# A change to a kernel

A Trainium2 kernel in Tile. Each change is traced through the code before it is run; then its result is given, and at the end why.

## The inputs

From the reference program:

~~~python
D_MODEL = 2048
BATCH = 1
SEQ = 512
DEPTH = 1
HEAD_DIM = 64
MIX_WIDTH = D_MODEL
SWA_WIDTH = 3 * MIX_WIDTH // 8
SWA_HEADS = SWA_WIDTH // HEAD_DIM
SWA_KV_HEADS = SWA_HEADS // 3
SWA_GROUP = SWA_HEADS // SWA_KV_HEADS
WINDOW = 128
SWA_BLOCK = 128
REL_BUCKETS = 32
REL_MAX_DIST = 128
GLA_WIDTH = 3 * MIX_WIDTH // 8
GLA_HEADS = 4
GLA_DV = GLA_WIDTH // GLA_HEADS
GLA_DK = GLA_DV // 2
GLA_LOWRANK = 16
GLA_CHUNK = 64
GATE_NORMALIZER = 16.0
GATE_LOG_MIN = -1.0
SB_WIDTH = MIX_WIDTH - SWA_WIDTH - GLA_WIDTH
SB_HEADS = SB_WIDTH // HEAD_DIM
SB_BLOCK = 128
D_FF = 4 * D_MODEL
RMS_EPS = 1e-6
NEG_INF = -1e30
PROJ_SIZES = (
    SWA_WIDTH, SWA_KV_HEADS * HEAD_DIM, SWA_KV_HEADS * HEAD_DIM,
    GLA_HEADS * GLA_DK, GLA_HEADS * GLA_DK, GLA_WIDTH, GLA_WIDTH, GLA_LOWRANK,
    SB_WIDTH, SB_WIDTH, SB_WIDTH,
)
PROJ_WIDTH = sum(PROJ_SIZES)
kernel_name = 'hybrid_swa_gla_stickbreak_block'
_drawn_inputs = setup_inputs
def setup_inputs(seed: int = 0) -> dict:
    key = jax.random.key(seed)
    ks = jax.random.split(key, 15)
    f32 = jnp.float32
    def nrm(k, shape, scale):
        return jax.random.normal(k, shape, f32) * scale
    def gain(k, shape):
        return 1.0 + 0.05 * jax.random.normal(k, shape, f32)
    return {
        'x': nrm(ks[0], (BATCH, SEQ, D_MODEL), 1.0),
        'norm_mix': gain(ks[1], (DEPTH, D_MODEL)),
        'w_in': nrm(ks[2], (DEPTH, D_MODEL, PROJ_WIDTH), D_MODEL ** -0.5),
        'swa_sinks': nrm(ks[3], (DEPTH, SWA_HEADS), 0.5),
        'rel_bias': nrm(ks[4], (REL_BUCKETS, SWA_HEADS), 0.5),
        'gla_gate_w': nrm(ks[5], (DEPTH, GLA_LOWRANK, GLA_HEADS * GLA_DK), GLA_LOWRANK ** -0.5),
        'gla_gate_b': nrm(ks[6], (DEPTH, GLA_HEADS * GLA_DK), 0.1),
        'gla_norm': gain(ks[7], (DEPTH, GLA_DV)),
        'swa_out_norm': gain(ks[8], (DEPTH, SWA_WIDTH)),
        'sb_out_norm': gain(ks[9], (DEPTH, SB_WIDTH)),
        'w_out': nrm(ks[10], (DEPTH, MIX_WIDTH, D_MODEL), MIX_WIDTH ** -0.5),
        'norm_mlp': gain(ks[11], (DEPTH, D_MODEL)),
        'w_mlp_in': nrm(ks[12], (DEPTH, D_MODEL, D_FF), D_MODEL ** -0.5),
        'w_mlp_out': nrm(ks[13], (DEPTH, D_FF, D_MODEL), D_FF ** -0.5),
        'norm_final': gain(ks[14], (D_MODEL,)),
    }
def setup_inputs(seed=0):
    import zlib
    import numpy as np
    out = dict(_drawn_inputs(seed))
    spreads = {}
    factors = {'swa_sinks': 5.782,
     'gla_gate_b': 4.081,
     'gla_norm': 10.212,
     'sb_out_norm': 7.697,
     'swa_out_norm': 4.263,
     'norm_mlp': 2.99}
    for name, (base, spread) in spreads.items():
        noise = np.random.default_rng([zlib.crc32(name.encode()), seed]).standard_normal(out[name].shape)
        drawn = base * np.exp(spread * noise) if base else spread * noise
        out[name] = __import__('jax').numpy.asarray(drawn.astype(out[name].dtype))
    for name, factor in factors.items():
        out[name] = (out[name] * factor).astype(out[name].dtype)
    return out
~~~

## The kernel

This version passes the check below.

~~~python
import math
from contextlib import ExitStack, nullcontext
import numpy as np
import concourse.bass as bass
import concourse.tile as tile
from concourse import mybir
from concourse._compat import with_exitstack
F32 = mybir.dt.float32
F32R = mybir.dt.float32r
BF16 = mybir.dt.bfloat16
I32 = mybir.dt.int32
AF = mybir.ActivationFunctionType
ALU = mybir.AluOpType
AX = mybir.AxisListType
P = 128
SEQ = 512
NT = SEQ // P
DM = 2048
DFF = 8192
HD = 64
SWA_H = 12
SWA_KV = 4
GLA_H = 4
DK = 96
DV = 192
LR = 16
SB_H = 8
EPS = 1e-6
NEG = -1e30
O_AQ, O_AK, O_AV = 0, 768, 1024
O_BQ, O_BK, O_BV, O_BR, O_LR = 1280, 1664, 2048, 2816, 3584
O_CQ, O_CK, O_CV = 3600, 4112, 4624
def host_constants():
    f = np.float32
    c = np.zeros((P, 4 * P + 2), f)
    i = np.arange(P)
    same = (i[:, None] // 64) == (i[None, :] // 64)
    c[:, 0:P] = np.eye(P, dtype=f)
    c[:, P : 2 * P] = ((i[:, None] <= i[None, :]) & same).astype(f)
    c[:, 2 * P : 3 * P] = ((i[:, None] > i[None, :]) & same).astype(f)
    c[:, 3 * P] = i < 64
    c[:, 3 * P + 1] = i >= 64
    c[:, 3 * P + 2 :] = np.where(i[None, :] >= i[:, None], f(NEG), f(0))
    dist = 255 - np.arange(384)
    inside = (dist >= 0) & (dist < 128)
    d = np.clip(dist, 0, 127)
    ratio = np.log(np.maximum(d, 1).astype(f) / f(16)) / f(math.log(128 / 16))
    large = np.minimum(16 + (ratio * f(16)).astype(np.int32), 31)
    bucket = np.where(d < 16, d, large)
    oh = np.zeros((33, 384), f)
    oh[bucket[inside], np.nonzero(inside)[0]] = 1
    oh[32] = np.where(inside, f(0), f(NEG))
    return c, oh
@with_exitstack
def trunk(ctx, tc, x, norm_mix, w_in, sinks, rel_bias, gate_w, gate_b, gla_norm,
          swa_norm, sb_norm, w_out, norm_mlp, w1, w2, norm_final, hconst, honehot, out):
    nc = tc.nc
    V, S, G, T = nc.vector, nc.scalar, nc.gpsimd, nc.tensor
    S.preload_act_table_set("natural_log_exp_and_others")
    cst = ctx.enter_context(tc.tile_pool(name="cst", bufs=1))
    wp = ctx.enter_context(tc.tile_pool(name="wp", bufs=2))
    tp4 = ctx.enter_context(tc.tile_pool(name="tp4", bufs=4))
    sm = ctx.enter_context(tc.tile_pool(name="sm", bufs=4))
    dp = ctx.enter_context(tc.tile_pool(name="dp", bufs=1, space=bass.MemoryType.DRAM))
    pg = ctx.enter_context(tc.tile_pool(name="pg", bufs=4, space=bass.MemoryType.PSUM))
    pz = ctx.enter_context(tc.tile_pool(name="pz", bufs=4, space=bass.MemoryType.PSUM))
    def bcast(src, n, parts=P):
        return src.rearrange("(o n) -> o n", o=1).broadcast_to([parts, n])
    ident = cst.tile([P, P], F32, name="ident")
    nc.sync.dma_start(ident, hconst[:, 0:P])
    mhalf = cst.tile([P, 4], F32, name="mhalf")
    V.memset(mhalf, -0.5)
    def rsqrt_mean(ss, n, width):
        v = sm.tile([P, n], F32, tag=f"v{n}", name="v")
        V.tensor_scalar(out=v, in0=ss, scalar1=1.0 / width, scalar2=EPS, op0=ALU.mult, op1=ALU.add)
        r = sm.tile([P, n], F32, tag=f"r{n}", name="r")
        G.tensor_tensor(out=r, in0=v, in1=mhalf[:, :n], op=ALU.pow)
        return r
    def split_psum(ps_ap, hi_ap, lo_ap):
        S.activation(hi_ap, ps_ap, AF.Copy)
        V.tensor_tensor(out=lo_ap, in0=ps_ap, in1=hi_ap.bitcast(F32), op=ALU.subtract)
    def weights(segs, first=True):
        parts = []
        with tc.high_priority() if first else nullcontext():
            raw = wp.tile([P, 4, 512], F32, tag="raw", name="raw", bufs=2)
            c = 0
            for ap in segs:
                w = ap.shape[1]
                nc.sync.dma_start(raw[:, :, c : c + w], ap.rearrange("(k p) n -> p k n", p=P))
                c += w
            for half in range(2):
                part = raw[:, 2 * half : 2 * half + 2]
                hi = wp.tile([P, 2, 512], F32R, tag="whi", name="whi", bufs=3)
                lo = wp.tile([P, 2, 512], F32R, tag="wlo", name="wlo", bufs=3)
                S.activation(hi, part, AF.Copy)
                V.tensor_tensor(out=lo, in0=part, in1=hi.bitcast(F32), op=ALU.subtract)
                parts.append((hi, lo))
        return parts
    def products(ps, stat, mov, first, last):
        (sh, sl), (mh, ml) = stat, mov
        T.matmul(ps, lhsT=sh, rhs=mh, start=first, stop=False)
        T.matmul(ps, lhsT=sh, rhs=ml, start=False, stop=False)
        T.matmul(ps, lhsT=sl, rhs=mh, start=False, stop=last)
    def gemm_block(groups, acts, orient, evac, ahead=None):
        banks = []
        ng = len(groups)
        for gi, segs in enumerate(groups):
            wt = ahead(gi) if ahead else weights(segs)
            ah, al = acts[gi]
            for j in range(4):
                if gi == 0:
                    banks.append(pg.tile([P, 512], F32, tag="acc", name="acc"))
                js = slice(j * P, (j + 1) * P)
                for k in range(4):
                    wh, wl = wt[k // 2]
                    kk = k % 2
                    first = gi == 0 and k == 0
                    last = gi == ng - 1 and k == 3
                    if orient == "A":
                        products(banks[j], (ah[:, k, js], al[:, k, js]), (wh[:, kk], wl[:, kk]), first, last)
                    else:
                        products(banks[j], (wh[:, kk, js], wl[:, kk, js]), (ah[:, k], al[:, k]), first, last)
                if gi == ng - 1:
                    evac(j, banks[j])
    ph1 = ExitStack()
    hp = ph1.enter_context(tc.tile_pool(name="hp", bufs=4, side="right"))
    p0 = ph1.enter_context(tc.tile_pool(name="p0", bufs=1))
    ps = ph1.enter_context(tc.tile_pool(name="ps", bufs=1))
    p1 = ph1.enter_context(tc.tile_pool(name="p1", bufs=1))
    def new_h(name):
        return (hp.tile([P, 4, 512], F32R, tag="hh", name=name + "h"),
                hp.tile([P, 4, 512], F32R, tag="hl", name=name + "l"))
    def t4k(name, shape):
        return tp4.tile(list(shape), F32, tag="t", name=name)
    def sa(name, shape=(P, 512), dt=F32):
        return ps.tile(list(shape), dt, tag="sa", name=name, bufs=6)
    def sb(name, shape=(P, 384), dt=F32):
        return p0.tile(list(shape), dt, tag="sb", name=name, bufs=6)
    def own(tag, bufs, name, shape=(P, 512), dt=F32):
        pool = ps if tag in ("raw2", "qkh", "v", "bias") else p0 if tag in ("bqk", "bv", "ob") else p1
        return pool.tile(list(shape), dt, tag=tag, name=name, bufs=bufs)
    def raw2(name):
        return own("raw2", 3, name)
    def qkh(name, shape=(P, 512), dt=F32):
        return own("qkh", 6, name, shape, dt)
    def stage(name):
        return own("stage", 3, name)
    def values(name):
        return own("v", 2, name, (P, NT, HD))
    def junk():
        return tp4.tile([P, 512], BF16, tag="junk", name="junk", bufs=2)
    def kgroups(cols):
        return [[w_in[g * 512 : (g + 1) * 512, a:b] for a, b in cols] for g in range(4)]
    gT = cst.tile([P, 16], F32, name="gT")
    nc.sync.dma_start(gT, norm_mix)
    hT = [new_h(f"hT{q}") for q in range(4)]
    ssq = sm.tile([P, NT, 4], F32, tag="ssq", name="ssq")
    cv_groups = kgroups([(O_CV, O_CV + 512)])
    cv_weights = {}
    for q in range(4):
        xs = []
        for t in range(NT):
            xt = [raw2] * 3 + [qkh] * 6 + [stage] * 3 + [sa] * 4
            xt = xt[4 * q + t]("xt")
            nc.sync.dma_start(xt, x[t * P : (t + 1) * P, q * 512 : (q + 1) * 512])
            xs.append(xt)
        if q < 2:
            cv_weights[q] = weights(cv_groups[q], False)
        for a in range(4):
            tp = pz.tile([P, 512], F32, tag="z", name="tp")
            for t in range(NT):
                T.transpose(out=tp[:, t * P : (t + 1) * P], in_=xs[t][:, a * P : (a + 1) * P], identity=ident)
            g = gT[:, 4 * q + a : 4 * q + a + 1]
            S.activation(hT[q][0][:, a], tp, AF.Copy, scale=g)
            V.scalar_tensor_tensor(out=hT[q][1][:, a], in0=tp, scalar=g, in1=hT[q][0][:, a].bitcast(F32),
                                   op0=ALU.mult, op1=ALU.subtract)
        for t in range(NT):
            S.activation(junk(), xs[t], AF.Square, accum_out=ssq[:, t, q : q + 1])
    ss4 = sm.tile([P, NT], F32, tag="ss4", name="ss4")
    V.reduce_sum(ss4, ssq, axis=AX.X)
    rt = cst.tile([P, NT], F32, name="rt")
    V.tensor_copy(rt, rsqrt_mean(ss4, NT, DM))
    R = p1.tile([P, SEQ], F32, name="R")
    ones = p1.tile([P, P], F32, name="ones")
    V.memset(ones, 1.0)
    def spread_rows():
        rp_ = pz.tile([P, 512], F32, tag="z", name="rps")
        for t in range(NT):
            diag = sb("diag", (P, P))
            V.tensor_scalar_mul(diag, ident, rt[:, t : t + 1])
            T.matmul(rp_[:, t * P : (t + 1) * P], lhsT=ones, rhs=diag, start=True, stop=True)
        V.tensor_copy(R, rp_)
    dmix = {k: dp.tile([SEQ, w], F32, name=f"dmix{k}") for k, w in ((1536, 512), (0, 512), (512, 256), (768, 256), (1024, 512))}
    ev = [0]
    def scale_out(dst, src, scale):
        ev[0] += 1
        if ev[0] % 2:
            S.activation(dst, src, AF.Copy, scale=scale)
        else:
            V.tensor_scalar_mul(dst, src, scale)
    def copy_out(dst, src):
        ev[0] += 1
        if ev[0] % 2:
            S.copy(dst, src)
        else:
            V.tensor_copy(dst, src)
    def ev_rows(dst):
        def f(j, ps):
            tl = stage("rows")
            scale_out(tl, ps, rt[:, j : j + 1])
            nc.sync.dma_start(dst(j), tl)
        return f
    def ev_cols(dst):
        def f(j, ps):
            tl = stage("cols")
            V.tensor_tensor(out=tl, in0=ps, in1=R, op=ALU.mult)
            nc.sync.dma_start(dst[j], tl)
        return f
    def pipeline(items, stages, between=None):
        state = [dict() for _ in items]
        for step in range(len(items) + len(stages) - 1):
            if between and step in between:
                between[step]()
            for si in range(len(stages) - 1, -1, -1):
                k = step - si
                if 0 <= k < len(items):
                    stages[si](state[k], *items[k])
    QS = HD ** -0.5
    dcv = dp.tile([SEQ, 512], F32, name="dcv")
    dcq, dck = ([dp.tile([P, SEQ], F32, name=f"{n}{j}") for j in range(4)] for n in ("dcq", "dck"))
    def cv_ahead(gi):
        return cv_weights[gi] if gi in cv_weights else weights(cv_groups[gi])
    gemm_block(cv_groups, hT, "A", ev_rows(lambda j: dcv[j * P : (j + 1) * P]), cv_ahead)
    spread_rows()
    con = p1.tile([P, 2 * P + 2], F32, name="con")
    nc.sync.dma_start(con, hconst[:, P : 3 * P + 2])
    tri = con[:, 0:P]
    later = con[:, P : 2 * P]
    ind = con[:, 2 * P : 2 * P + 2]
    negf = sb("negf", (P, P))
    nc.sync.dma_start(negf, hconst[:, 3 * P + 2 :])
    identb = p0.tile([P, P], BF16, name="identb")
    negb = p0.tile([P, P], BF16, name="negb")
    V.tensor_copy(identb, ident)
    V.tensor_copy(negb, negf)
    sinkb = ps.tile([P, SWA_H], F32, name="sinkb")
    nc.sync.dma_start(sinkb, bcast(sinks, SWA_H))
    ggla = p1.tile([P, DV], F32, name="ggla")
    nc.sync.dma_start(ggla, bcast(gla_norm, DV))
    gw2 = p1.tile([33, 384], F32, name="gw2")
    nc.sync.dma_start(gw2[0:16], gate_w)
    nc.sync.dma_start(gw2[16:32], gate_w)
    nc.sync.dma_start(gw2[32:33], gate_b.rearrange("(o n) -> o n", o=1))
    rb = p1.tile([33, SWA_H], F32, name="rb")
    nc.sync.dma_start(rb[0:32], rel_bias)
    V.memset(rb[32:33], 1.0)
    oh = sa("oh", (33, 384))
    nc.sync.dma_start(oh, honehot)
    bps = pz.tile([P, 512], F32, tag="z", name="bps")
    T.matmul(bps[:SWA_H, :384], lhsT=rb, rhs=oh, start=True, stop=True)
    bv_sb = sa("bv_sb", (SWA_H, 384))
    V.tensor_copy(bv_sb, bps[:SWA_H, :384])
    bdram = dp.tile([SWA_H, P, 384], F32, name="bdram")
    nc.sync.dma_start(bdram, bv_sb.rearrange("h (o c) -> h o c", o=1).broadcast_to([SWA_H, P, 384]))
    gemm_block(kgroups([(O_CQ, O_CQ + 512)]), hT, "W", ev_cols(dcq))
    gemm_block(kgroups([(O_CK, O_CK + 512)]), hT, "W", ev_cols(dck))
    def twice(src):
        raw = raw2("raw2")
        for u in range(2):
            nc.sync.dma_start(raw[u * HD : (u + 1) * HD], src)
        return raw
    def split_q(raw):
        qh = qkh("qh", dt=F32R)
        S.activation(qh, raw, AF.Copy, scale=QS)
        hi = slice(HD, P)
        V.scalar_tensor_tensor(out=qh[hi], in0=raw[hi], scalar=QS, in1=qh[hi].bitcast(F32),
                               op0=ALU.mult, op1=ALU.subtract)
        return qh
    def split_k(raw):
        kh = qkh("kh", dt=F32R)
        kl = qkh("kl", (HD, 512), F32R)
        S.activation(kh, raw, AF.Copy)
        V.tensor_tensor(out=kl, in0=raw[:HD], in1=kh[:HD].bitcast(F32), op=ALU.subtract)
        return kh, kl
    def qk(z, qh, qs, k, ks, last=True):
        kh, kl = k
        T.matmul(z, lhsT=qh[:, qs], rhs=kh[:, ks], start=True, stop=False, skip_group_check=True)
        T.matmul(z, lhsT=qh[:HD, qs], rhs=kl[:, ks], start=False, stop=last, skip_group_check=True)
    hd, oC = {}, {}
    oc = [t4k("oc", (P, 2, 512)) for _ in range(2)]
    def sb_load(st, h, i):
        if i == 0:
            rows = slice(h % 2 * HD, h % 2 * HD + HD)
            v = values("cv")
            hd[h] = [twice(dcq[h // 2][rows]), twice(dck[h // 2][rows]), v]
            nc.sync.dma_start(v, dcv[:, h * HD : (h + 1) * HD].rearrange("(j p) d -> p j d", p=P))
    def sb_split(st, h, i):
        if i == 0:
            q, k, v = hd[h]
            hd[h] = split_q(q), split_k(k), v
    def sb_logits(st, h, i):
        n = (i + 1) * P
        m = max(n, 256)
        z = st["z"] = pz.tile([P, 512], F32, tag="z", name="z")
        qh, k, _ = hd[h]
        qk(z[:, :m], qh, slice(i * P, n), k, slice(0, m), False)
        T.matmul(z[:, i * P : n], lhsT=identb, rhs=negb, start=False, stop=True, skip_group_check=True)
        e = st["e"] = sa("e")
        S.activation(e[:, :n], z[:, :n], AF.Abs)
        S.activation(e[:, :n], e[:, :n], AF.Exp, scale=-1.0)
        S.activation(e[:, :n], e[:, :n], AF.Ln, bias=1.0)
    def sb_weights(st, h, i):
        n = (i + 1) * P
        z, e = st["z"], st["e"]
        V.scalar_tensor_tensor(out=e[:, :n], in0=z[:, :n], scalar=0.0, in1=e[:, :n], op0=ALU.max, op1=ALU.add)
        c = st["c"] = sa("c")
        rev = slice(n - 1, None, -1)
        V.tensor_tensor_scan(out=c[:, rev], data0=e[:, rev], data1=e[:, rev],
                             initial=0.0, op0=ALU.add, op1=ALU.bypass)
        V.tensor_tensor(out=c[:, :n], in0=z[:, :n], in1=c[:, :n], op=ALU.subtract)
        S.activation(c[:, :n], c[:, :n], AF.Exp)
    def sb_transpose(st, h, i):
        n = (i + 1) * P
        tp = pz.tile([P, 512], F32, tag="z", name="wtp")
        for j in range(i + 1):
            T.transpose(out=tp[:, j * P : (j + 1) * P], in_=st["c"][:, j * P : (j + 1) * P], identity=ident)
        wT = st["wT"] = sa("wT")
        copy_out(wT[:, :n], tp[:, :n])
    def sb_values(st, h, i):
        u = h % 2
        if i == 0 and u == 0:
            oC[h // 2] = pz.tile([P, 512], F32, tag="z", name="oC")
        o = oC[h // 2]
        c = i * P + u * HD
        for j in range(i + 1):
            T.matmul(o[:, c : c + HD], lhsT=st["wT"][:, j * P : (j + 1) * P], rhs=hd[h][2][:, j],
                     start=(i == 0 and u == 0 and j == 0), stop=(i == NT - 1 and u == 1 and j == i),
                     skip_group_check=True)
        if u == 1 and i == NT - 1:
            for a in range(2):
                copy_out(oc[a][:, :, h // 2 * P : (h // 2 + 1) * P],
                         o[:, a * 256 : (a + 1) * 256].rearrange("p (i c) -> p i c", i=2))
    pipeline([(h, i) for h in range(SB_H) for i in range(NT)],
             [sb_load, sb_split, sb_logits, sb_weights, sb_transpose, sb_values])
    gsb = sa("gsb")
    nc.sync.dma_start(gsb, bcast(sb_norm, 512))
    ss = sm.tile([P, NT], F32, tag="ss4", name="ss4")
    for i in range(NT):
        S.activation(junk(), oc[i // 2][:, i % 2], AF.Square, accum_out=ss[:, i : i + 1])
    r = rsqrt_mean(ss, NT, 512)
    for i in range(NT):
        o = oc[i // 2][:, i % 2]
        V.scalar_tensor_tensor(out=o, in0=o, scalar=r[:, i : i + 1], in1=gsb, op0=ALU.mult, op1=ALU.mult)
        nc.sync.dma_start(dmix[1536][i * P : (i + 1) * P], o)
    dsil = [dp.tile([P, 768], F32, name=f"dsil{t}") for t in range(NT)]
    dav = dp.tile([SEQ, 256], F32, name="dav")
    def silu_rows(j, ps, c0):
        n = ps.shape[1]
        b, e = own("bqk", 3, "br", (P, 384))[:, :n], own("bv", 3, "sil", (P, 384))[:, :n]
        V.tensor_scalar_mul(b, ps, rt[:, j : j + 1])
        S.activation(e, b, AF.Abs)
        S.activation(e, e, AF.Exp, scale=-1.0)
        S.activation(e, e, AF.Ln, bias=1.0)
        V.scalar_tensor_tensor(out=e, in0=b, scalar=0.0, in1=e, op0=ALU.min, op1=ALU.subtract)
        S.activation(e, e, AF.Exp)
        V.tensor_tensor(out=e, in0=b, in1=e, op=ALU.mult)
        nc.sync.dma_start(dsil[j][:, c0 : c0 + n], e)
    def ev_avr(j, ps):
        a = own("avst", 1, "av", (P, 256))
        S.activation(a, ps[:, :256], AF.Copy, scale=rt[:, j : j + 1])
        nc.sync.dma_start(dav[j * P : (j + 1) * P], a)
        silu_rows(j, ps[:, 256:], 0)
    gemm_block(kgroups([(O_AV, O_AV + 256), (O_BR, O_BR + 256)]), hT, "A", ev_avr)
    def ev_br(j, ps):
        for u in range(2):
            silu_rows(j, ps[:, u * 256 : (u + 1) * 256], 256 + u * 256)
    gemm_block(kgroups([(O_BR + 256, O_BR + 768)]), hT, "A", ev_br)
    lraw = sa("lraw", (P, 16, LR))
    nc.sync.dma_start(lraw, w_in[:, O_LR : O_LR + LR].rearrange("(k p) n -> p k n", p=P))
    lsp = sa("lsp", (P, 16, 2 * LR), F32R)
    S.activation(lsp[:, :, 0:LR], lraw, AF.Copy)
    V.tensor_tensor(out=lsp[:, :, LR:], in0=lraw, in1=lsp[:, :, 0:LR].bitcast(F32), op=ALU.subtract)
    lps = pz.tile([P, 512], F32, tag="z", name="lps")
    for k in range(16):
        ah, al = hT[k // 4]
        T.matmul(lps[: 2 * LR], lhsT=lsp[:, k], rhs=ah[:, k % 4], start=(k == 0), stop=False)
        T.matmul(lps[: 2 * LR], lhsT=lsp[:, k], rhs=al[:, k % 4], start=False, stop=(k == 15))
    blr = p1.tile([33, 512], F32, tag="blr", name="blr")
    V.memset(blr[32:33], 1.0)
    V.tensor_tensor(out=blr[0:32], in0=lps[0:32], in1=R[0:32], op=ALU.mult)
    dbc = [[dp.tile([P, 512], F32, name=f"dbc{i}{t}") for t in range(NT)] for i in range(3)]
    def b_block(i):
        gemm_block(kgroups([(O_BQ + i * 512, O_BQ + (i + 1) * 512)]), hT, "A", ev_rows(lambda j: dbc[i][j]))
    b_block(0)
    b_block(1)
    def b_rows(tag, name, t, c0):
        tl = own(tag, 3, name, (P, 384))
        a = 0
        while a < 384:
            i, c = divmod(c0 + a, 512)
            n = min(384 - a, 512 - c)
            nc.sync.dma_start(tl[:, a : a + n], dbc[i][t][:, c : c + n])
            a += n
        return tl
    trim = tri.bitcast(I32).rearrange("p (o q) -> p o q", o=1).broadcast_to([P, 4, P])
    gst = [None]
    def gl_load(st, t):
        st["bq"], st["bk"] = b_rows("bqk", "bq", t, 0), b_rows("bqk", "bk", t, 384)
    def gl_gates(st, t):
        ts = slice(t * P, (t + 1) * P)
        zp = pz.tile([P, 512], F32, tag="z", name="gate")
        T.matmul(zp[:, :384], lhsT=blr[:, ts], rhs=gw2, start=True, stop=True)
        g = sb("g")
        S.activation(g, zp[:, :384], AF.Abs)
        S.activation(g, g, AF.Exp, scale=-1.0)
        S.activation(g, g, AF.Ln, bias=1.0)
        V.scalar_tensor_tensor(out=g, in0=zp[:, :384], scalar=0.0, in1=g, op0=ALU.min, op1=ALU.subtract)
        V.tensor_scalar(out=g, in0=g, scalar1=1.0 / 16.0, scalar2=-1.0, op0=ALU.mult, op1=ALU.max)
        bp = pz.tile([P, 512], F32, tag="z", name="bcum")
        T.matmul(bp[:, :384], lhsT=tri, rhs=g, start=True, stop=True)
        qd, ki, ke = st["qd"], st["ki"], st["ke"] = sb("qd"), sb("ki"), sb("ke")
        S.activation(qd, bp[:, :384], AF.Exp)
        S.activation(ki, bp[:, :384], AF.Exp, scale=-1.0)
        V.scalar_tensor_tensor(out=qd, in0=st["bq"], scalar=DK ** -0.5, in1=qd, op0=ALU.mult, op1=ALU.mult)
        G.tensor_tensor(out=ki, in0=st["bk"], in1=ki, op=ALU.mult)
        lp = pz.tile([P, 512], F32, tag="z", name="blater")
        T.matmul(lp[:, :384], lhsT=later, rhs=g, start=True, stop=True)
        for h in range(GLA_H):
            T.matmul(lp[:DK, 384 + 2 * h : 386 + 2 * h], lhsT=g[:, h * DK : (h + 1) * DK], rhs=ind, start=True, stop=True)
        S.activation(ke, lp[:, :384], AF.Exp)
        dec = st["dec"] = sm.tile([P, 8], F32, tag="dec", name="dec")
        S.activation(dec[:DK], lp[:DK, 384:392], AF.Exp)
        G.tensor_tensor(out=ke, in0=st["bk"], in1=ke, op=ALU.mult)
    def gl_scores(st, t):
        if t:
            load_v(st, t)
        for nm in ("qd", "ki"):
            tp = pz.tile([P, 512], F32, tag="z", name="gtp")
            for h in range(GLA_H):
                T.transpose(out=tp[:DK, h * P : (h + 1) * P], in_=st[nm][:, h * DK : (h + 1) * DK], identity=ident)
            dT = st[nm + "T"] = t4k("dT", (P, 512))
            copy_out(dT[:DK], tp[:DK])
        sp = pz.tile([P, 512], F32, tag="z", name="sp")
        for h in range(GLA_H):
            hs = slice(h * P, (h + 1) * P)
            T.matmul(sp[:, hs], lhsT=st["kiT"][:DK, hs], rhs=st["qdT"][:DK, hs], start=True, stop=True)
        sc = st["sc"] = sa("sc")
        G.memset(sc, 0.0)
        V.copy_predicated(sc.rearrange("p (h q) -> p h q", q=P), trim, sp.rearrange("p (h q) -> p h q", q=P))
    def load_v(st, t):
        st["bv"] = b_rows("bv", "bva", t, 768), b_rows("bv", "bvb", t, 1152)
    def gl_values(st, t):
        if t == 0:
            load_v(st, t)
        prev = []
        ke, dec, qdT, sc = (st[n] for n in ("ke", "dec", "qdT", "sc"))
        for c in range(2):
            state = gst[0]
            prev.append(state)
            if t == NT - 1 and c == 1:
                break
            cs = slice(c * 64, c * 64 + 64)
            new = tp4.tile([DK, 768], F32, tag="t1", name="st", bufs=2)
            for pr, vt in enumerate(st["bv"]):
                dsp = pz.tile([P, 512], F32, tag="z", name="dsp")
                for u in range(2):
                    h = 2 * pr + u
                    us = slice(u * DV, (u + 1) * DV)
                    T.matmul(dsp[:DK, us], lhsT=ke[cs, h * DK : (h + 1) * DK], rhs=vt[cs, us], start=True, stop=True)
                for u in range(2):
                    h = 2 * pr + u
                    hv = slice(h * DV, (h + 1) * DV)
                    us = slice(u * DV, (u + 1) * DV)
                    if state is None:
                        V.tensor_copy(new[:, hv], dsp[:DK, us])
                    else:
                        V.scalar_tensor_tensor(out=new[:, hv], in0=state[:, hv], scalar=dec[:DK, 2 * h + c : 2 * h + c + 1],
                                               in1=dsp[:DK, us], op0=ALU.mult, op1=ALU.add)
            gst[0] = new
        ssb = sm.tile([P, GLA_H], F32, tag="ssb", name="ssb")
        ob = []
        for pr, vt in enumerate(st["bv"]):
            o = pz.tile([P, 512], F32, tag="z", name="oB")
            for u in range(2):
                h = 2 * pr + u
                us = slice(u * DV, (u + 1) * DV)
                hv = slice(h * DV, (h + 1) * DV)
                T.matmul(o[:, us], lhsT=sc[:, h * P : (h + 1) * P], rhs=vt[:, us], start=(u == 0), stop=False,
                         skip_group_check=True)
                for c in range(2):
                    if prev[c] is not None:
                        cs = slice(c * 64, c * 64 + 64)
                        T.matmul(o[cs, us], lhsT=qdT[:DK, h * P + c * 64 : h * P + c * 64 + 64], rhs=prev[c][:, hv],
                                 start=False, stop=(u == 1 and c == 1), skip_group_check=True)
            for u in range(2):
                h = 2 * pr + u
                S.activation(junk()[:, :DV], o[:, u * DV : (u + 1) * DV], AF.Square, accum_out=ssb[:, h : h + 1])
            obp = own("ob", 3, "ob", (P, 384))
            V.tensor_copy(obp, o[:, :384])
            ob.append(obp)
        st["ob"], st["r"] = ob, rsqrt_mean(ssb, GLA_H, DV)
        st["sil"] = own("gsil", 1, "sil", (P, 768))
        nc.sync.dma_start(st["sil"], dsil[t])
    def gl_out(st, t):
        ts = slice(t * P, (t + 1) * P)
        for h in range(GLA_H):
            a = st["ob"][h // 2][:, h % 2 * DV : h % 2 * DV + DV]
            V.scalar_tensor_tensor(out=a, in0=a, scalar=st["r"][:, h : h + 1], in1=ggla, op0=ALU.mult, op1=ALU.mult)
        for pr in range(2):
            a = st["ob"][pr]
            G.tensor_tensor(out=a, in0=a, in1=st["sil"][:, pr * 384 : (pr + 1) * 384], op=ALU.mult)
        nc.sync.dma_start(dmix[768][ts], st["ob"][0][:, :256])
        nc.sync.dma_start(dmix[1024][ts, :128], st["ob"][0][:, 256:])
        nc.sync.dma_start(dmix[1024][ts, 128:], st["ob"][1])
    pipeline([(t,) for t in range(NT)], [gl_load, gl_gates, gl_scores, gl_values, gl_out],
             {3: lambda: b_block(2)})
    daqk = [[dp.tile([P, SEQ], F32, name=f"daqk{half}{j}") for j in range(4)] for half in range(2)]
    def aqk_block(half):
        gemm_block(kgroups([(O_AQ + 384 * half, O_AQ + 384 * half + 384), (O_AK + 128 * half, O_AK + 128 * half + 128)]),
                   hT, "W", ev_cols(daqk[half]))
    aqk_block(0)
    oa = [t4k("oa", (P, 768)) for _ in range(NT)]
    kv, qb, sw, oA = {}, {}, {}, {}
    def sw_load(st, h, ip):
        if ip:
            return
        g = h // 3
        blk = daqk[h // 6]
        if h % 3 == 0:
            v = values("av")
            kv[g] = [twice(blk[3][g % 2 * HD : (g % 2 + 1) * HD]), v]
            nc.sync.dma_start(v, dav[:, g * HD : (g + 1) * HD].rearrange("(j p) d -> p j d", p=P))
        bias = own("bias", 2, "bias", (P, 256))
        bsrc = bdram[h]
        nc.sync.dma_start(bias, bass.AP(bsrc.tensor, bsrc.offset + P - 1, [[383, P], [1, 256]]))
        qb[h] = [twice(blk[h % 6 // 2][h % 2 * HD : (h % 2 + 1) * HD]), bias]
    def sw_split(st, h, ip):
        if ip:
            return
        g = h // 3
        if h % 3 == 0:
            kv[g][0] = split_k(kv[g][0])
        qb[h][0] = split_q(qb[h][0])
    def sw_logits(st, h, ip):
        if h % 2 == 0 and ip == 0:
            sw[h // 2] = [sm.tile([P, NT, 2], F32, tag=n, name=n, bufs=3) for n in ("mx", "nm", "den")]
        mx, nm, den = sw[h // 2]
        qh, bias = qb[h]
        z = pz.tile([P, 512], F32, tag="z", name="z")
        L = st["L"] = sa("L")
        for u in range(2):
            i = 2 * ip + u
            k0 = max(i - 1, 0) * P
            qk(z[:, u * 256 : (u + 1) * 256], qh, slice(i * P, (i + 1) * P), kv[h // 3][0], slice(k0, k0 + 256))
        for u in range(2):
            i = 2 * ip + u
            n = 256 if i else P
            us = slice(u * 256, u * 256 + n)
            V.tensor_tensor_reduce(out=L[:, us], in0=z[:, us], in1=bias[:, 256 - n :], scale=1.0,
                                   scalar=sinkb[:, h : h + 1], op0=ALU.add, op1=ALU.max,
                                   accum_out=mx[:, i, h % 2 : h % 2 + 1])
        ii = slice(2 * ip, 2 * ip + 2)
        V.tensor_scalar_mul(nm[:, ii, h % 2], mx[:, ii, h % 2], -1.0)
    def sw_probs(st, h, ip):
        mx, nm, den = sw[h // 2]
        hu = slice(h % 2, h % 2 + 1)
        for u in range(2):
            i = 2 * ip + u
            us = slice(u * 256, u * 256 + (256 if i else P))
            S.activation(st["L"][:, us], st["L"][:, us], AF.Exp, bias=nm[:, i, hu], accum_out=den[:, i, hu])
    def sw_transpose(st, h, ip):
        pool, tag = (pz, "z") if h < 7 else (pg, "acc")
        tp = pool.tile([P, 512], F32, tag=tag, name="ptp")
        pT = st["pT"] = sa("pT")
        for u in range(2):
            for j in range(2 if ip + u else 1):
                s = u * 256 + j * P
                T.transpose(out=tp[:, s : s + P], in_=st["L"][:, s : s + P], identity=ident)
        if ip:
            copy_out(pT, tp)
        else:
            copy_out(pT[:, :P], tp[:, :P])
            copy_out(pT[:, 256:], tp[:, 256:])
    def sw_values(st, h, ip):
        hu, hq = h % 2, h // 2
        if hu == 0 and ip == 0:
            oA[hq] = pz.tile([P, 512], F32, tag="z", name="oA")
        o = oA[hq]
        v = kv[h // 3][1]
        for u in range(2):
            i = 2 * ip + u
            c = i * P + hu * HD
            for j in range(2 if i else 1):
                s = u * 256 + j * P
                T.matmul(o[:, c : c + HD], lhsT=st["pT"][:, s : s + P], rhs=v[:, max(i - 1, 0) + j],
                         start=(hu == 0 and i == 0 and j == 0), stop=(hu == 1 and i == NT - 1 and j == 1),
                         skip_group_check=True)
        if hu == 0 or ip == 0:
            return
        mx, nm, den = sw[hq]
        es = sm.tile([P, NT, 2], F32, tag="es", name="es")
        pair = sinkb[:, h - 1 : h + 1].rearrange("p (o a) -> p o a", o=1).broadcast_to([P, NT, 2])
        V.tensor_tensor(out=es, in0=pair, in1=mx, op=ALU.subtract)
        S.activation(es, es, AF.Exp)
        V.tensor_tensor(out=es, in0=es, in1=den, op=ALU.add)
        V.reciprocal(es, es)
        for i in range(NT):
            V.tensor_tensor(out=oa[i][:, hq * P : (hq + 1) * P].rearrange("p (a d) -> p a d", a=2),
                            in0=o[:, i * P : (i + 1) * P].rearrange("p (a d) -> p a d", a=2),
                            in1=es[:, i].rearrange("p (a o) -> p a o", o=1).broadcast_to([P, 2, HD]), op=ALU.mult)
    pipeline([(h, ip) for h in range(SWA_H) for ip in range(2)],
             [sw_load, sw_split, sw_logits, sw_probs, sw_transpose, sw_values],
             {12: lambda: aqk_block(1)})
    gswa = [sa("gswa", (P, 384)) for _ in range(2)]
    for c in range(2):
        nc.sync.dma_start(gswa[c], bcast(swa_norm[c * 384 : (c + 1) * 384], 384))
    ss = sm.tile([P, NT, 2], F32, tag="ss8", name="ss8")
    for i in range(NT):
        for c in range(2):
            S.activation(junk()[:, :384], oa[i][:, c * 384 : (c + 1) * 384], AF.Square, accum_out=ss[:, i, c : c + 1])
    ssr = sm.tile([P, NT], F32, tag="ss4", name="ss4")
    V.reduce_sum(ssr, ss, axis=AX.X)
    r = rsqrt_mean(ssr, NT, 768)
    for i in range(NT):
        for c in range(2):
            o = oa[i][:, c * 384 : (c + 1) * 384]
            V.scalar_tensor_tensor(out=o, in0=o, scalar=r[:, i : i + 1], in1=gswa[c], op0=ALU.mult, op1=ALU.mult)
        nc.sync.dma_start(dmix[0][i * P : (i + 1) * P], oa[i][:, :512])
        nc.sync.dma_start(dmix[512][i * P : (i + 1) * P], oa[i][:, 512:])
    ph1.close()
    s1 = ctx.enter_context(tc.tile_pool(name="s1", bufs=16, side="right", reuse_waits="tile"))
    s2 = ctx.enter_context(tc.tile_pool(name="s2", bufs=14, side="right", reuse_waits="tile"))
    rp = ctx.enter_context(tc.tile_pool(name="rp", bufs=2, reuse_waits="tile"))
    def slot(pool, name, shape, dt=F32):
        return pool.tile(list(shape), dt, tag="s", name=name)
    nbank = [0]
    def bank(name):
        ring = [(pg, "acc")] * 4 + [(pz, "z")] * 4
        pool, tag = ring[nbank[0] % 8]
        nbank[0] += 1
        return pool.tile([P, 512], F32, tag=tag, name=name)
    def add(out_, a, b, eng=G):
        eng.tensor_tensor(out=out_, in0=a, in1=b, op=ALU.add)
    def sub(out_, a, b, eng=G):
        eng.tensor_tensor(out=out_, in0=a, in1=b, op=ALU.subtract)
    ORDER = ("A11", "S1", "S2", "A12", "S3", "S4", "A22")
    ORDER0 = ("A11", "A12", "S1", "S2", "S4", "S3", "A22")
    def t_operands(quad, order):
        b11, b12, b21, b22 = ([quad(i, j, h) for h in range(2)] for i in (1, 2) for j in (1, 2))
        shape = [P, b11[0].shape[1], b11[0].shape[2]]
        def diff(o, a, b):
            for h in range(2):
                sub(o[h], a[h], b[h])
        t1 = []
        src = {"A11": b11, "S1": t1, "S2": b11, "A12": b21, "S3": b12, "S4": b22, "A22": b21}
        for p in order:
            with tc.high_priority():
                if p == "A11":
                    t1.extend(tp4.tile(shape, F32, tag="t1", name="t1", bufs=2) for _ in range(2))
                    diff(t1, b12, b11)
                    diff(b12, b22, b12)
                elif p == "S1":
                    diff(b11, b22, t1)
                elif p == "A22":
                    diff(b21, b21, b11)
                res = []
                for half in src[p]:
                    hi = wp.tile(shape, F32R, tag="whi", name="whi", bufs=3)
                    lo = wp.tile(shape, F32R, tag="wlo", name="wlo", bufs=3)
                    S.activation(hi, half, AF.Copy)
                    V.tensor_tensor(out=lo, in0=half, in1=hi.bitcast(F32), op=ALU.subtract)
                    res.append((hi, lo))
            yield p, res
    def raw_tiles(srcs):
        res = []
        with tc.high_priority():
            for i, ap in enumerate(srcs):
                raw = (wp, rp)[i // 2].tile([P, 4, 512], F32, tag="raw", name="raw", bufs=2)
                nc.sync.dma_start(raw, ap.rearrange("(k p) n -> p k n", p=P))
                res.append(raw)
        return res
    def strassen(quad, sops, mm, nb, after, order=ORDER, before=None):
        X = Y = Z = None
        for p, wt in t_operands(quad, order):
            if before:
                before(p)
            if p == "A11":
                X = dst = [bank("X") for _ in range(nb)]
            elif p == "S1":
                Z = dst = [bank("Z") for _ in range(nb)]
            elif p == "A12":
                Y = dst = [bank("Y") for _ in range(nb)]
            else:
                dst = Z if p == "S4" else X
            for h in range(2):
                mm(dst, sops[p], wt[h], h, h == 0 and p in ("A11", "S1", "A12"))
            after(p, X, Y, Z)
    def row_group(acc, sops, wsrc, k1, k2, done=None):
        for np_ in range(2):
            raws = raw_tiles([wsrc[k : k + 512, n * 1024 + np_ * 512 : n * 1024 + np_ * 512 + 512]
                              for k in (k1, k2) for n in range(2)])
            def quad(i, j, h):
                return raws[2 * (i - 1) + j - 1][:, 2 * h : 2 * h + 2]
            def mm(dst, s, wt, h, start):
                (sh, sl, _), (wh, wl) = s, wt
                for u in range(2):
                    us = slice(u * P, (u + 1) * P)
                    for k in range(2):
                        kc = 2 * h + k
                        T.matmul(dst[u], lhsT=sh[:, kc, us], rhs=wh[:, k], start=start and k == 0, stop=False, skip_group_check=True)
                        T.matmul(dst[u], lhsT=sh[:, kc, us], rhs=wl[:, k], start=False, stop=False, skip_group_check=True)
                        T.matmul(dst[u], lhsT=sl[:, kc, us], rhs=wh[:, k], start=False, stop=h == 1 and k == 1, skip_group_check=True)
            def after(p, X, Y, Z):
                todo = {"A11": (X, 0, 0), "S1": (Z, 1, 1), "S2": (X, 0, 1), "A12": (Y, 0, 0),
                        "S3": (X, 1, 1), "S4": (Z, 0, 1), "A22": (X, 1, 0)}[p]
                bk, th, nh = todo
                for u in range(2):
                    a = acc[2 * th + u][nh][:, np_ * 512 : np_ * 512 + 512]
                    V.tensor_tensor(out=a, in0=bk[u], in1=a, op=ALU.add)
                if done:
                    done(p, np_)
            strassen(quad, sops, mm, 2, after)
    places = [s1] * 8 + [s2] * 3
    def new_op():
        pool = places.pop(0)
        return slot(pool, "sh", (P, 4, 256), F32R), slot(pool, "sl", (P, 4, 256), F32R), pool
    def will_free(*names_ops):
        places.extend(op[2] for op in names_ops)
    def split_bank(ps, hi, lo):
        S.activation(hi, ps, AF.Copy)
        V.tensor_tensor(out=lo, in0=ps, in1=hi.bitcast(F32), op=ALU.subtract)
    def nat_transpose(nat, op, u):
        ps = bank("tp")
        for k in range(4):
            T.transpose(out=ps[:, k * P : (k + 1) * P], in_=nat[:, k * P : (k + 1) * P], identity=ident)
        us = slice(u * P, (u + 1) * P)
        split_bank(ps.rearrange("p (k q) -> p k q", q=P), op[0][:, :, us], op[1][:, :, us])
    def load_acc(src):
        rows = []
        for t in range(NT):
            rows.append([slot(s2, "acc", (P, 1024)) for _ in range(2)])
            for nh in range(2):
                nc.sync.dma_start(rows[t][nh], src(t, nh))
        return rows
    def s_operands(a, put, spare, eng, order=ORDER):
        def each(f, o, x, y):
            for u, tiles in enumerate(zip(o, x, y)):
                f(*tiles, eng[u % len(eng)])
        t = []
        for p in order:
            if p == "S1":
                each(sub, a[1, 1], a[1, 1], a[2, 1])
                each(add, a[2, 1], a[2, 1], a[2, 2])
            elif p == "S2":
                t.extend(spare())
                each(sub, t, a[2, 2], a[1, 1])
            elif p == "S4":
                each(sub, a[1, 2], a[1, 2], t)
            put(p, {"A11": a[1, 1], "S1": a[2, 1], "S2": t, "A12": a[1, 2], "S3": a[1, 1],
                    "S4": a[1, 2], "A22": a[2, 2]}[p])
            yield p
    QUADS = ((1, 1), (2, 1), (2, 2), (1, 2))
    def mixed_operands(k1, k2, tile_=lambda n: tp4.tile([P, 2, 512], F32, tag="t", name=n)):
        a, sops = {}, {}
        for i, j in QUADS:
            n = tile_("nat")
            k0, c0 = (k1, k2)[j - 1], 0
            while c0 < 512:
                src = dmix[k0 + c0]
                w = src.shape[1]
                nc.sync.dma_start(n[:, :, c0 : c0 + w], src[(i - 1) * 256 : i * 256].rearrange("(u p) c -> p u c", p=P))
                c0 += w
            a[i, j] = [n]
        def put(name, tiles):
            op = sops[name] = new_op()
            for u in range(2):
                nat_transpose(tiles[0][:, u], op, u)
        list(s_operands(a, put, lambda: [tile_("nat")], (V,)))
        will_free(*(sops[p] for p in ORDER))
        return sops
    sops = mixed_operands(1536, 1024, lambda n: slot(s2, n, (P, 2, 512)))
    acc = load_acc(lambda t, nh: x[t * P : (t + 1) * P, nh * 1024 : (nh + 1) * 1024])
    row_group(acc, sops, w_out, 1536, 1024)
    sops = mixed_operands(0, 512)
    dx2 = [[dp.tile([P, 1024], F32, name=f"dx2{t}{nh}") for nh in range(2)] for t in range(NT)]
    gml = []
    for nh in range(2):
        g = tp4.tile([P, 1024], F32, tag="t", name="gml")
        nc.sync.dma_start(g, bcast(norm_mlp[nh * 1024 : (nh + 1) * 1024], 1024))
        gml.append(g)
    up_ops = {}
    xsq = [sm.tile([P, 4], F32, tag="ssq4", name="xsq") for _ in range(NT)]
    quad = {(th + 1, nh + 1): [acc[2 * th + u][nh] for u in range(2)] for th in range(2) for nh in range(2)}
    places.extend([s2] * 3)
    def put2(name, tiles):
        ops = up_ops[name] = [new_op(), new_op()]
        for u in range(2):
            for h in range(2):
                nat_transpose(tiles[u][:, h * 512 : (h + 1) * 512], ops[h], u)
    def norm_rows(th):
        for u in range(2):
            t = 2 * th + u
            ss = sm.tile([P, 1], F32, tag="ss", name="ss")
            V.reduce_sum(ss, xsq[t], axis=AX.X)
            r = rsqrt_mean(ss, 1, DM)
            for nh in range(2):
                q = quad[th + 1, nh + 1]
                dst = q[u]
                if (th, nh) == (1, 0):
                    dst = tp4.tile([P, 1024], F32, tag="t", name="hn")
                V.scalar_tensor_tensor(out=dst, in0=q[u], scalar=r, in1=gml[nh], op0=ALU.mult, op1=ALU.mult)
                q[u] = dst
    FINAL = {"A12": (0, 0), "S3": (1, 1), "S4": (0, 1), "A22": (1, 0)}
    def squares(sq, p, np_):
        if p in FINAL:
            th, nh = FINAL[p]
            for u in range(2):
                t = 2 * th + u
                junk = tp4.tile([P, 512], BF16, tag="junk", name="junk", bufs=2)
                S.activation(junk, acc[t][nh][:, np_ * 512 : np_ * 512 + 512], AF.Square,
                             accum_out=sq[t][:, 2 * np_ + nh : 2 * np_ + nh + 1])
    def x2_done(p, np_):
        squares(xsq, p, np_)
        if p in FINAL:
            th, nh = FINAL[p]
            for u in range(2):
                t = 2 * th + u
                cs = slice(np_ * 512, np_ * 512 + 512)
                nc.sync.dma_start(dx2[t][nh][:, cs], acc[t][nh][:, cs])
        if np_ == 1 and p == "S4":
            norm_rows(0)
    row_group(acc, sops, w_out, 0, 512, x2_done)
    up_gen = s_operands(quad, put2, lambda: [acc[2 + u][0] for u in range(2)], (V, G), ORDER0)
    def up_operand(p):
        assert next(up_gen) == p
        if p == "A12":
            norm_rows(1)
    NG = DFF // 1024
    da = [dp.tile([1024, SEQ], F32, name=f"da{g}") for g in range(NG)]
    for b in range(DFF // 512):
        raws = raw_tiles([w1[k * 512 : (k + 1) * 512, b * 512 : (b + 1) * 512] for k in range(4)])
        def wquad(i, j, h):
            return raws[2 * (i - 1) + h][:, :, (j - 1) * 256 : j * 256]
        def mm(dst, s, wt, h, start):
            (sh, sl, _), (wh, wl) = s[h], wt
            for j in range(2):
                js = slice(j * P, (j + 1) * P)
                o = dst[0][:, j * 256 : (j + 1) * 256]
                for k in range(4):
                    T.matmul(o, lhsT=wh[:, k, js], rhs=sh[:, k], start=start and j == 0 and k == 0, stop=False, skip_group_check=True)
                    T.matmul(o, lhsT=wh[:, k, js], rhs=sl[:, k], start=False, stop=False, skip_group_check=True)
                    T.matmul(o, lhsT=wl[:, k, js], rhs=sh[:, k], start=False, stop=h == 1 and k == 3, skip_group_check=True)
        ot = [tp4.tile([P, 2, 512], F32, tag="t", name="ot") for _ in range(2)]
        def view(th, nh):
            return ot[nh][:, :, th * 256 : (th + 1) * 256]
        def finish(th, nh):
            v = view(th, nh)
            G.tensor_tensor(out=v, in0=v, in1=v, op=ALU.mult)
        def after(p, X, Y, Z):
            bk = {"S1": Z, "S4": Z, "A12": Y}.get(p, X)[0].rearrange("p (j q) -> p j q", j=2)
            th, nh, first = {"A11": (0, 0, 1), "S1": (1, 1, 1), "S2": (0, 1, 1), "A12": (0, 0, 0),
                             "S3": (1, 1, 0), "S4": (0, 1, 0), "A22": (1, 0, 1)}[p]
            v = view(th, nh)
            if p == "A22":
                S.activation(v, bk, AF.Relu)
            elif first:
                S.copy(v, bk)
            else:
                V.tensor_tensor(out=v, in0=bk, in1=v, op=ALU.add)
                S.activation(v, v, AF.Relu)
            if not first or p == "A22":
                finish(th, nh)
        strassen(wquad, up_ops, mm, 1, after, *((ORDER0, up_operand) if b == 0 else ()))
        for nh in range(2):
            r0 = b % 2 * 512 + nh * 256
            nc.sync.dma_start(da[b // 2][r0 : r0 + 256].rearrange("(j p) q -> p j q", p=P), ot[nh])
    fsq = [sm.tile([P, 4], F32, tag="ssq4", name="fsq") for _ in range(NT)]
    gfin = []
    def finish_rows(t):
        ss = sm.tile([P, 1], F32, tag="ss", name="ss")
        V.reduce_sum(ss, fsq[t], axis=AX.X)
        r = rsqrt_mean(ss, 1, DM)
        for nh in range(2):
            V.scalar_tensor_tensor(out=acc[t][nh], in0=acc[t][nh], scalar=r, in1=gfin[nh], op0=ALU.mult, op1=ALU.mult)
            nc.sync.dma_start(out[t * P : (t + 1) * P, nh * 1024 : (nh + 1) * 1024], acc[t][nh])
    def y_done(p, np_):
        squares(fsq, p, np_)
        if np_ == 1 and p in ("S4", "A22"):
            th = 0 if p == "S4" else 1
            for u in range(2):
                finish_rows(2 * th + u)
    will_free(*(op for p in ORDER for op in up_ops[p]))
    del places[11:]
    def down_operands(g):
        a, sops = {}, {}
        for i, j in QUADS:
            if g == 0 and j == 2:
                v = slot(s2, "av", (P, 4, 256))
            else:
                v = tp4.tile([P, 4, 256], F32, tag="t", name="av")
            k0 = (j - 1) * 512
            nc.sync.dma_start(v, da[g][k0 : k0 + 512, (i - 1) * 256 : i * 256].rearrange("(k p) q -> p k q", p=P))
            a[i, j] = [v]
        def put(name, tiles):
            op = sops[name] = new_op()
            S.activation(op[0], tiles[0], AF.Copy)
            V.tensor_tensor(out=op[1], in0=tiles[0], in1=op[0].bitcast(F32), op=ALU.subtract)
        list(s_operands(a, put, lambda: [tp4.tile([P, 4, 256], F32, tag="t", name="av")], (G,)))
        will_free(*(sops[p] for p in ORDER))
        return sops
    for g in range(NG):
        sops = down_operands(g)
        if g == 0:
            acc = load_acc(lambda t, nh: dx2[t][nh])
        if g == NG - 1:
            for nh in range(2):
                gt = slot(s2, "gfin", (P, 1024))
                nc.sync.dma_start(gt, bcast(norm_final[nh * 1024 : (nh + 1) * 1024], 1024))
                gfin.append(gt)
        row_group(acc, sops, w2, g * 1024, g * 1024 + 512, y_done if g == NG - 1 else None)
_INS = ['x', 'norm_mix', 'w_in', 'swa_sinks', 'rel_bias', 'gla_gate_w', 'gla_gate_b', 'gla_norm',
        'swa_out_norm', 'sb_out_norm', 'w_out', 'norm_mlp', 'w_mlp_in', 'w_mlp_out', 'norm_final']
def kernel(**inputs):
    import concourse.bacc as _bacc
    from concourse.bass_utils import run_bass_kernel_spmd as _run
    nc = _bacc.Bacc("TRN2", target_bir_lowering=False, num_devices=1)
    arrays, args = {}, []
    def add(name, a):
        arrays[name] = a
        args.append(nc.dram_tensor(name, a.shape, mybir.dt.from_np(a.dtype), kind="ExternalInput").ap())
    for name in _INS:
        a = np.ascontiguousarray(inputs[name])
        if name not in ("rel_bias", "norm_final"):
            a = a[0]
        if name == "norm_mix":
            a = a.reshape(16, P).T
        add(f"in_{name}", np.ascontiguousarray(a))
    c, oh = host_constants()
    add("const_masks", c)
    add("const_buckets", oh)
    args.append(nc.dram_tensor("out", (SEQ, DM), F32, kind="ExternalOutput").ap())
    with tile.TileContext(nc, schedule_with_timeline_sim=True) as tc:
        trunk(tc, *args)
    r = _run(nc, [arrays], core_ids=[0])
    return np.asarray(r.results[0]["out"]).reshape(1, SEQ, DM)
~~~

## The check

Each version is built for the chip and then run in the instruction-level simulator with its race detector on. The run must end, and the outputs must be finite and agree with the reference within bounds. A version can fail by a data race, a semaphore race, a deadlock, NaN or inf, wrong values, a read of memory that it has not written, or a refusal by the build. The simulator fills memory that was never written with NaN and refuses most reads of bytes that still belong to an earlier tile. Tile gives a tile its slot at its first write; tiles of one tag take their slots in the order in which the code first writes them, while other ready work may be reordered; a deadlock over slots is found when the kernel is built. The race detector takes semaphore waits and drains, with what follows from them, as order. Queue order serves between TensorE's matmuls and transposes, except in the row-tile case below; on another engine it does not order a compute instruction's write after an earlier compute instruction's read, whatever the distance. It also counts as data races, when nothing orders them, two engines on one PSUM bank and 32-partition quadrant, reads included; two matmuls from different row tiles of one tiling mode into one bank and quadrant; and two Pool instructions in which different Q7 cores both read or both write the same 16 partitions, the cores being counted from each operand's start partition. A wait on an engine's compute instruction covers its earlier compute instructions. Most reads of SBUF or PSUM bytes last written under another tensor's name are refused, padding included.

## Change 1, to the kernel above

~~~diff
--- before.py
+++ after.py
@@ -629,7 +629,8 @@
         nc.sync.dma_start(dmix[512][i * P : (i + 1) * P], oa[i][:, 512:])
     ph1.close()
     s1 = ctx.enter_context(tc.tile_pool(name="s1", bufs=16, side="right", reuse_waits="tile"))
-    s2 = ctx.enter_context(tc.tile_pool(name="s2", bufs=14, side="right", reuse_waits="tile"))
+    s3 = ctx.enter_context(tc.tile_pool(name="s3", bufs=6, side="right", reuse_waits="tile"))
+    s2 = ctx.enter_context(tc.tile_pool(name="s2", bufs=8, side="right", reuse_waits="tile"))
     rp = ctx.enter_context(tc.tile_pool(name="rp", bufs=2, reuse_waits="tile"))
     def slot(pool, name, shape, dt=F32):
         return pool.tile(list(shape), dt, tag="s", name=name)
@@ -720,7 +721,7 @@
                 if done:
                     done(p, np_)
             strassen(quad, sops, mm, 2, after)
-    places = [s1] * 8 + [s2] * 3
+    places = [s1] * 8 + [s3] * 3
     def new_op():
         pool = places.pop(0)
         return slot(pool, "sh", (P, 4, 256), F32R), slot(pool, "sl", (P, 4, 256), F32R), pool
@@ -778,7 +779,7 @@
         list(s_operands(a, put, lambda: [tile_("nat")], (V,)))
         will_free(*(sops[p] for p in ORDER))
         return sops
-    sops = mixed_operands(1536, 1024, lambda n: slot(s2, n, (P, 2, 512)))
+    sops = mixed_operands(1536, 1024, lambda n: slot(s3, n, (P, 2, 512)))
     acc = load_acc(lambda t, nh: x[t * P : (t + 1) * P, nh * 1024 : (nh + 1) * 1024])
     row_group(acc, sops, w_out, 1536, 1024)
     sops = mixed_operands(0, 512)
@@ -890,7 +891,7 @@
             for u in range(2):
                 finish_rows(2 * th + u)
     will_free(*(op for p in ORDER for op in up_ops[p]))
-    del places[11:]
+    places = [pool for pool in places if pool is not s2]
     def down_operands(g):
         a, sops = {}, {}
         for i, j in QUADS:
@@ -913,8 +914,9 @@
         if g == 0:
             acc = load_acc(lambda t, nh: dx2[t][nh])
         if g == NG - 1:
+            pool = places.pop(0)
             for nh in range(2):
-                gt = slot(s2, "gfin", (P, 1024))
+                gt = slot(pool, "gfin", (P, 1024))
                 nc.sync.dma_start(gt, bcast(norm_final[nh * 1024 : (nh + 1) * 1024], 1024))
                 gfin.append(gt)
         row_group(acc, sops, w2, g * 1024, g * 1024 + 512, y_done if g == NG - 1 else None)
~~~

### Trace

1. The diff, in order.
 - Pools: `s2` of 14 slots becomes `s3` (6) plus `s2` (8), both on the right side, tag "s".
 - `places` starts as `[s1] * 8 + [s3] * 3`.
 - The first `mixed_operands` puts "nat" tiles in `s3`.
 - `del places[11:]` becomes a filter dropping `s2`.
 - `gfin` tiles come from `places.pop(0)`, not `s2`.

2. Space. Every "s" tile is 4096 bytes per partition: (4,256), (2,512) and (1024,) in 4-byte types. 16+14 slots become 16+6+8, again 30. Growth is zero, and no tile exceeds its slot.

3. Names. `places = [pool for pool in places if pool is not s2]` rebinds a variable of `trunk`; do `new_op` and `will_free` still see it? They close over the variable, not the list object, and neither assigns it, so both get the new list. `pool = places.pop(0)` is a `trunk` local; `new_op`, `bank`, `own` and `slot` have their own `pool`.

4. First mix. Four nats take four `s3` slots, and the S2 spare takes a fifth, of 6. Seven ops pop `s1` seven times, 14 of 16 slots. `will_free` appends seven `s1`, so `places` = [s1, s3×3, s1×7]. `load_acc` fills `s2` with exactly 8 tiles and waits for no nat.

5. Second mix. A11 takes the last two `s1` slots. S1, S2 and A12 take `s3`, 6 slots, needing all five first nats released; those are read only by the first set's transposes and DVE subtractions, which depend on nothing later. S3, S4 and A22 take `s1` slots that the first row group releases. The list left is [s1×5, s3×3, s1×3].

6. Up operands. Three `s2` entries are appended, making 14, and ORDER0 pops two each: A11 s1,s1; A12 s1,s1; S1 s1,s3; S2 s3,s3; S4 s1,s1; S3 s1,s2; A22 s2,s2. Can the `s2` requests be met while `acc` holds all 8 slots? The spare t is `acc[2 + u][0]`, last read by S4's subtraction, and `a[1, 2]` is last read by S4's transposes: 4 slots free before S3's second op. S3's own second op takes 2; after S3, `a[1, 1]` frees 2 more. A22's two ops need 4 and find 2 + 2, while `a[2, 2]` keeps the last two. `hn` stands in for quadrant (2,1) in `tp4`. Each request waits only on earlier code; no cycle.

7. Filter. `will_free` walks ORDER: s1,s1 / s1,s3 / s3,s3 / s1,s1 / s1,s2 / s1,s1 / s2,s2. Without the three `s2`, 11 entries stay: L = [s1×3, s3×3, s1×5]. That is 8 `s1` ops (16 slots) and 3 `s3` ops (6 slots), matching capacity.

8. Group 0 down. Two "av" tiles need `s2`: the six up-op slots may be busy, but the two of `a[2, 2]` are released after A22's transposes. Then eight `acc` tiles need all of `s2`. The up ops go with block b=15; "av" goes after the S2, S4 and A22 operand work, whose ops sit in `s1` and `s3`. None waits on `acc`, so the loads proceed. Later groups keep `acc` alone in `s2`, with operands elsewhere: no contention.

9. Middle and last group. Each group pops 7 and appends the same 7 in ORDER, so L rotates by 7. Group 1 starts at index 7: s1×4, then s1×3 as group 0 releases them. Group 7 starts at 49 mod 11 = 5: one `s3` op and six `s1` ops, 12 slots. After it the head is index 56 mod 11 = 1, which is `s1`. `gfin` needs two of the remaining four slots, which may hold group 6 operands until `row_group` 6 ends. That group does not read `gfin`. The pop removes the entry, and no later group pops.

10. Data and hazards. `gfin` is written by `dma_start` from `norm_final` under its own name before `finish_rows` reads it as `in1`; the op is VectorE on SBUF, unchanged. Do moved addresses leave a race with phase-one tiles? The three pools lie over closed pools, and each new tile is a Tile allocation whose first DMA or write is tracked against earlier owners; phase one never needs phase-two work. PSUM, matmuls and semaphores are untouched by the diff.

11. Forecast. Values keep their formulas and slot counts balance at every transition. The riskiest new access is the `acc` load into an exactly full `s2` in group 0; it is closed by "av" and up ops releasing without needing `acc`. A pass is expected.

Verdict before the run: it passes the check (chance of passing: 89 in 100).

### Result

The version passed the check.

## Why change 1 passed

A near version deadlocked:

~~~text
DeadlockException: Deadlock detected!
Tile sh_14261 (needed by I-14263, InstActivation from kernel.py::907) is waiting for a slot of tag 's' of pool 's2' (bufs=8); all of that tag's slots are held by acc_13701, acc_13702, acc_13705, acc_13706, acc_13709, acc_13710, acc_13713, acc_13714.
Tile raw_14548 (needed by I-14549, InstDMACopy from kernel.py::680) is waiting for a slot of tag 'raw' (without tag= or offset=, a tile's tag is its name) of pool 'rp' (bufs=2); all of that tag's slots are held by raw_14286, raw_14288.
[cut]
~~~

From that version to this one:

~~~diff
--- before.py
+++ after.py
@@ -892,5 +892,5 @@
                 finish_rows(2 * th + u)
     will_free(*(op for p in ORDER for op in up_ops[p]))
-    del places[11:]
+    places = [pool for pool in places if pool is not s2]
     def down_operands(g):
         a, sops = {}, {}
~~~

The weakest place is the down projection. From group 0 to the end `load_acc` keeps eight `acc` tiles, and `s2` now has `bufs=8`, so an operand placed in `s2` then could never get a slot.

After the up operands, `will_free` appends in `ORDER`: s1×3, s3×3, s1×3, s2, s1, s1, s2, s2. The line `places = [pool for pool in places if pool is not s2]` removes all three `s2` entries. Eight `s1` and three `s3` remain, so 16 and 6 slots, exactly those pools' sizes.

The near version's `del places[11:]` keeps the first eleven by position: the `s2` at index 9 stays and one `s1` is lost. Group 0 pops indices 0 to 6. Group 1 starts at 7, so its third operand, S2, draws `s2`. The message says that `sh_14261` waits for an `s2` slot while eight `acc` tiles hold all of them; that it is group 1's S2 is derived, hence likely. `acc` is released only after groups that need this operand. The `raw_14548` wait is likely a consequence.

In the parent kernel the same `del` stood beside 14 slots in `s2`, six beyond `acc`, so group 1's one operand in `s2` could get its two slots. The deciding rule, that a tile waits for a slot of its own tag and pool, comes from the message. Nothing reached a chip from the near version, and the pass settles nothing there.

The trace in hindsight. The forecast was right. Step 7 decided it: it walked `will_free`, found `s2` at three entries and showed that eleven `s1` and `s3` entries remain. Step 8 adds that `acc` then has `s2` to itself, and step 9's starts, 7 for group 1 and 5 for group 7, recount correctly. No step that the forecast rests on is false; step 5 names only DVE subtractions as readers of the nats, where S1 also has an `add`, which changes no release. Step 10's answer on moved addresses rested on Tile tracking earlier owners, not on printed lines. The run settles for the simulator the doubts over the exactly full `s2` in steps 6 and 8, and over the `gfin` slots in step 9.

To carry over. When a slot pool is split so that long-lived tiles fill one part exactly, replay the list that hands out pools across the loop's groups. Check that no later entry names the full pool; a cut by position can keep one.
